# MoE phase of a one-layer encoder: all expert pairs after the first two fetch tokens by indirect gather, and the freed X and MIX memory holds a seventh set of prefetched expert weights

A Trainium2 kernel in raw Bass, reviewed for correctness before it was run.

## The reference

~~~python
import jax, jax.numpy as jnp
from jax import lax
import numpy as np
D_MODEL = 1024
BATCH = 1
SEQ = 512
DEPTH = 1
D_MIX = D_MODEL
EPS = 1e-6
GLA_HEADS = 4
GLA_DK = D_MODEL // 32
GLA_DV = D_MODEL // 16
GLA_QK = GLA_HEADS * GLA_DK
GLA_W = GLA_HEADS * GLA_DV
GLA_RANK = 16
GLA_TAU = 16.0
GLA_CHUNK = 64
FNET_GROUPS = 4
FNET_DG = D_MODEL // 16
FNET_W = FNET_GROUPS * FNET_DG
MLA_HEADS = 8
MLA_NOPE = D_MODEL // 16
MLA_ROPE = D_MODEL // 32
MLA_V = D_MODEL // 16
MLA_Q_RANK = D_MODEL // 4
MLA_KV_RANK = D_MODEL // 8
MLA_W = MLA_HEADS * MLA_V
ROPE_THETA = 10000.0
Q_BLOCK = 128
IN_SPLITS = (GLA_QK, GLA_QK, GLA_W, GLA_W, GLA_RANK, GLA_RANK, FNET_W, MLA_Q_RANK, MLA_KV_RANK, MLA_ROPE)
IN_WIDTH = GLA_QK * 2 + GLA_W * 2 + GLA_RANK * 2 + FNET_W + MLA_Q_RANK + MLA_KV_RANK + MLA_ROPE
N_GROUPS = 4
EXPERTS_PER_GROUP = 8
N_EXPERTS = N_GROUPS * EXPERTS_PER_GROUP
TOP_K = 2
D_EXPERT = D_MODEL // 4
kernel_name = "hybrid_gla_fnet_mla_hmoe_encoder"
def rms_norm(x, g):
    xf = x.astype(jnp.float32)
    y = xf * lax.rsqrt(jnp.mean(xf * xf, axis=-1, keepdims=True) + EPS)
    return (y * g.astype(jnp.float32)).astype(x.dtype)
def rope_tables(positions):
    inv = 1.0 / (ROPE_THETA ** (jnp.arange(0, MLA_ROPE, 2, dtype=jnp.float32) / MLA_ROPE))
    ang = positions.astype(jnp.float32)[..., None] * inv
    return jnp.cos(ang), jnp.sin(ang)
def apply_rope(x, cos, sin):
    x1, x2 = jnp.split(x.astype(jnp.float32), 2, axis=-1)
    return jnp.concatenate([x1 * cos - x2 * sin, x1 * sin + x2 * cos], axis=-1).astype(x.dtype)
def gla_direction(q, k, v, log_a, inclusive):
    B, S, H, dk = q.shape
    dv = v.shape[-1]
    C = GLA_CHUNK
    N = S // C
    f32 = jnp.float32
    qc = q.astype(f32).reshape(B, N, C, H, dk)
    kc = k.astype(f32).reshape(B, N, C, H, dk)
    vc = v.astype(f32).reshape(B, N, C, H, dv)
    b = jnp.cumsum(log_a.reshape(B, N, C, H, dk), axis=2)
    b_last = b[:, :, -1]
    q_dec = qc * jnp.exp(b)
    k_inv = kc * jnp.exp(-b)
    k_end = kc * jnp.exp(b_last[:, :, None] - b)
    mask = jnp.tril(jnp.ones((C, C), dtype=bool), 0 if inclusive else -1)
    att = jnp.where(mask, jnp.einsum('bnihd,bnjhd->bnhij', q_dec, k_inv), 0.0)
    o_intra = jnp.einsum('bnhij,bnjhv->bnihv', att, vc)
    kv = jnp.einsum('bnjhd,bnjhv->nbhdv', k_end, vc)
    decay = jnp.exp(b_last).transpose(1, 0, 2, 3)
    def step(state, inp):
        kv_n, dec_n = inp
        return dec_n[..., None] * state + kv_n, state
    _, s_prev = lax.scan(step, jnp.zeros((B, H, dk, dv), f32), (kv, decay))
    o_inter = jnp.einsum('bnihd,nbhdv->bnihv', q_dec, s_prev)
    return (o_intra + o_inter).reshape(B, S, H, dv)
def gla_mixer(q, k, v, g, a_f, a_b, wa_f, ba_f, wa_b, ba_b, norm_g):
    B, S, _ = q.shape
    qh = q.reshape(B, S, GLA_HEADS, GLA_DK) * (GLA_DK ** -0.5)
    kh = k.reshape(B, S, GLA_HEADS, GLA_DK)
    vh = v.reshape(B, S, GLA_HEADS, GLA_DV)
    log_af = (jax.nn.log_sigmoid((a_f @ wa_f + ba_f).astype(jnp.float32)) / GLA_TAU).reshape(B, S, GLA_HEADS, GLA_DK)
    log_ab = (jax.nn.log_sigmoid((a_b @ wa_b + ba_b).astype(jnp.float32)) / GLA_TAU).reshape(B, S, GLA_HEADS, GLA_DK)
    o_f = gla_direction(qh, kh, vh, log_af, True)
    o_b = jnp.flip(gla_direction(jnp.flip(qh, 1), jnp.flip(kh, 1), jnp.flip(vh, 1), jnp.flip(log_ab, 1), False), 1)
    o = rms_norm(o_f + o_b, norm_g).reshape(B, S, GLA_W)
    return (o * jax.nn.silu(g.astype(jnp.float32))).astype(q.dtype)
def fnet_mixer(u, w_mix):
    B, S, _ = u.shape
    uf = u.astype(jnp.float32).reshape(B, S, FNET_GROUPS, FNET_DG)
    f = jnp.fft.fft2(uf, axes=(1, 3), norm='ortho').real
    y = jnp.einsum('bsgc,gcd->bsgd', f, w_mix.astype(jnp.float32))
    return y.reshape(B, S, FNET_W).astype(u.dtype)
def mla_mixer(c_q, c_kv, k_r, cos, sin, q_norm_g, w_uq, kv_norm_g, w_ukv):
    B, S, _ = c_q.shape
    q = (rms_norm(c_q, q_norm_g) @ w_uq).reshape(B, S, MLA_HEADS, MLA_NOPE + MLA_ROPE)
    q_nope = q[..., :MLA_NOPE]
    q_rope = apply_rope(q[..., MLA_NOPE:], cos[:, :, None], sin[:, :, None])
    kv = (rms_norm(c_kv, kv_norm_g) @ w_ukv).reshape(B, S, MLA_HEADS, MLA_NOPE + MLA_V)
    k_nope = kv[..., :MLA_NOPE]
    v = kv[..., MLA_NOPE:]
    k_rope = apply_rope(k_r, cos, sin)
    scale = (MLA_NOPE + MLA_ROPE) ** -0.5
    nb = S // Q_BLOCK
    qn_blocks = q_nope.reshape(B, nb, Q_BLOCK, MLA_HEADS, MLA_NOPE).transpose(1, 0, 2, 3, 4)
    qr_blocks = q_rope.reshape(B, nb, Q_BLOCK, MLA_HEADS, MLA_ROPE).transpose(1, 0, 2, 3, 4)
    def attend(blk):
        qn, qr = blk
        s = (jnp.einsum('bqhd,bkhd->bhqk', qn, k_nope, preferred_element_type=jnp.float32)
             + jnp.einsum('bqhr,bkr->bhqk', qr, k_rope, preferred_element_type=jnp.float32)) * scale
        p = jax.nn.softmax(s, axis=-1)
        return jnp.einsum('bhqk,bkhv->bqhv', p.astype(v.dtype), v)
    o = lax.map(attend, (qn_blocks, qr_blocks))
    return o.transpose(1, 0, 2, 3, 4).reshape(B, S, MLA_W)
def hier_moe(h, w_rg, b_rg, w_re, b_re, w_gate, w_up, w_down):
    B, S, D = h.shape
    t = h.reshape(B * S, D)
    f32 = jnp.float32
    grp_p = jax.nn.softmax((t @ w_rg + b_rg).astype(f32), axis=-1)
    grp_w, grp_idx = lax.top_k(grp_p, 1)
    exp_logits = (t @ w_re + b_re).astype(f32).reshape(-1, N_GROUPS, EXPERTS_PER_GROUP)
    in_grp = jnp.einsum('tg,tge->te', jax.nn.one_hot(grp_idx[:, 0], N_GROUPS, dtype=f32), exp_logits)
    e_w, e_idx = lax.top_k(jax.nn.softmax(in_grp, axis=-1), TOP_K)
    e_w = e_w / jnp.sum(e_w, axis=-1, keepdims=True)
    expert_id = grp_idx * EXPERTS_PER_GROUP + e_idx
    combine = jnp.sum(jax.nn.one_hot(expert_id, N_EXPERTS, dtype=f32) * (grp_w * e_w)[..., None], axis=1)
    y = jnp.zeros(t.shape, f32)
    for e in range(N_EXPERTS):
        he = jax.nn.silu(t @ w_gate[e]) * (t @ w_up[e])
        y = y + combine[:, e:e + 1] * (he @ w_down[e]).astype(f32)
    return y.reshape(B, S, D).astype(h.dtype)
def setup_inputs(seed: int = 0) -> dict:
    key = jax.random.key(seed)
    ks = jax.random.split(key, 32)
    nrm = lambda k, shape, s: jax.random.normal(k, shape, jnp.float32) * s
    gain = lambda k, shape: 1.0 + 0.02 * jax.random.normal(k, shape, jnp.float32)
    L = DEPTH
    x = jax.random.normal(ks[0], (BATCH, SEQ, D_MODEL), jnp.float32)
    positions = (jnp.arange(SEQ, dtype=jnp.int32)[None, :]
                 + jax.random.randint(ks[1], (BATCH, 1), 0, 1024, dtype=jnp.int32))
    return {
        "x": x,
        "positions": positions,
        "norm1_g": gain(ks[2], (L, D_MODEL)),
        "w_in": nrm(ks[3], (L, D_MODEL, IN_WIDTH), D_MODEL ** -0.5),
        "gla_wa_f": nrm(ks[4], (L, GLA_RANK, GLA_QK), GLA_RANK ** -0.5),
        "gla_ba_f": nrm(ks[5], (L, GLA_QK), 0.1),
        "gla_wa_b": nrm(ks[6], (L, GLA_RANK, GLA_QK), GLA_RANK ** -0.5),
        "gla_ba_b": nrm(ks[7], (L, GLA_QK), 0.1),
        "gla_norm_g": gain(ks[8], (L, GLA_DV)),
        "fnet_w": nrm(ks[9], (L, FNET_GROUPS, FNET_DG, FNET_DG), FNET_DG ** -0.5),
        "mla_q_norm_g": gain(ks[10], (L, MLA_Q_RANK)),
        "mla_w_uq": nrm(ks[11], (L, MLA_Q_RANK, MLA_HEADS * (MLA_NOPE + MLA_ROPE)), MLA_Q_RANK ** -0.5),
        "mla_kv_norm_g": gain(ks[12], (L, MLA_KV_RANK)),
        "mla_w_ukv": nrm(ks[13], (L, MLA_KV_RANK, MLA_HEADS * (MLA_NOPE + MLA_V)), MLA_KV_RANK ** -0.5),
        "w_out": nrm(ks[14], (L, D_MIX, D_MODEL), D_MIX ** -0.5),
        "norm2_g": gain(ks[15], (L, D_MODEL)),
        "moe_w_rg": nrm(ks[16], (L, D_MODEL, N_GROUPS), D_MODEL ** -0.5),
        "moe_b_rg": nrm(ks[17], (L, N_GROUPS), 0.01),
        "moe_w_re": nrm(ks[18], (L, D_MODEL, N_EXPERTS), D_MODEL ** -0.5),
        "moe_b_re": nrm(ks[19], (L, N_EXPERTS), 0.01),
        "moe_w_gate": nrm(ks[20], (L, N_EXPERTS, D_MODEL, D_EXPERT), D_MODEL ** -0.5),
        "moe_w_up": nrm(ks[21], (L, N_EXPERTS, D_MODEL, D_EXPERT), D_MODEL ** -0.5),
        "moe_w_down": nrm(ks[22], (L, N_EXPERTS, D_EXPERT, D_MODEL), D_EXPERT ** -0.5),
        "final_norm_g": gain(ks[23], (D_MODEL,)),
    }
def reference(x, positions, norm1_g, w_in, gla_wa_f, gla_ba_f, gla_wa_b, gla_ba_b, gla_norm_g, fnet_w,
              mla_q_norm_g, mla_w_uq, mla_kv_norm_g, mla_w_ukv, w_out, norm2_g, moe_w_rg, moe_b_rg,
              moe_w_re, moe_b_re, moe_w_gate, moe_w_up, moe_w_down, final_norm_g):
    cos, sin = rope_tables(positions)
    split_at = [int(i) for i in np.cumsum(IN_SPLITS)[:-1]]
    for l in range(DEPTH):
        xn = rms_norm(x, norm1_g[l])
        proj = xn @ w_in[l]
        gq, gk, gv, gg, gaf, gab, fu, cq, ckv, kr = jnp.split(proj, split_at, axis=-1)
        o_gla = gla_mixer(gq, gk, gv, gg, gaf, gab, gla_wa_f[l], gla_ba_f[l], gla_wa_b[l], gla_ba_b[l], gla_norm_g[l])
        o_fnet = fnet_mixer(fu, fnet_w[l])
        o_mla = mla_mixer(cq, ckv, kr, cos, sin, mla_q_norm_g[l], mla_w_uq[l], mla_kv_norm_g[l], mla_w_ukv[l])
        x = x + jnp.concatenate([o_gla, o_fnet, o_mla], axis=-1) @ w_out[l]
        x = x + hier_moe(rms_norm(x, norm2_g[l]), moe_w_rg[l], moe_b_rg[l], moe_w_re[l], moe_b_re[l],
                         moe_w_gate[l], moe_w_up[l], moe_w_down[l])
    return rms_norm(x, final_norm_g)
_drawn_inputs = setup_inputs
def setup_inputs(seed=0):
    import zlib
    import numpy as np
    out = dict(_drawn_inputs(seed))
    spreads = {}
    factors = {'gla_ba_b': 3.368,
     'gla_norm_g': 37.336,
     'mla_q_norm_g': 5.451,
     'mla_kv_norm_g': 8.0,
     'moe_b_rg': 52.168,
     'moe_b_re': 30.048,
     'final_norm_g': 8.45,
     'gla_wa_f': 3.16,
     'gla_ba_f': 6.002,
     'gla_wa_b': 3.155,
     'norm2_g': 8.0}
    for name, (base, spread) in spreads.items():
        noise = np.random.default_rng([zlib.crc32(name.encode()), seed]).standard_normal(out[name].shape)
        drawn = base * np.exp(spread * noise) if base else spread * noise
        out[name] = __import__('jax').numpy.asarray(drawn.astype(out[name].dtype))
    for name, factor in factors.items():
        out[name] = (out[name] * factor).astype(out[name].dtype)
    return out
~~~

## The kernel before

This version passed the check below.

Parts that the change does not touch are left out, as marked.

~~~python
from contextlib import ExitStack
import numpy as np
import concourse.bass as bass
from concourse import mybir
F32 = mybir.dt.float32
I32 = mybir.dt.int32
ALU = mybir.AluOpType
ACT = mybir.ActivationFunctionType
AX = mybir.AxisListType.X
P = 128
D = 1024
S = 512
T = S // P
C = D // P
EPS = 1e-6
GQ, GK, GV, GG, GA, FU, CQ, CKV, KR, W_IN = 0, 128, 256, 512, 768, 800, 1056, 1312, 1440, 1472
GH, GDK, GDV, TAU, CHUNK = 4, 32, 64, 16.0, 64
NCH = S // CHUNK
FREQ = S // 2 + 1
MH, NOPE, ROPE, MV = 8, 64, 32, 64
QD = NOPE + ROPE
HALF = ROPE // 2
NG, EPG, NE, DE = 4, 8, 32, 256
BLOCK = 64
RING = 4
FIRST = RING + 2
TURNS = (NE - FIRST) // RING
GATHERED = (2, 3, 4)
OVB = S // BLOCK
STACK, ONE_UP, SMALL = 65, 65 + NG + NE, 65 + NG + NE + BLOCK
EMPTY = 4096.0
NBIG = -1.0e30
MAGIC = 12582912.0
TWO_PI_PARTS = (6.28125, 0.0019350051879882812, 3.019916e-07, -1.9551e-11)
def psum_plan():
    plan, fills, frees = {}, [0] * 8, [0] * 8
    def use(key, bank, readers=1, fill=1):
        fills[bank] += fill
        before = frees[bank]
        frees[bank] += readers
        plan[key] = (bank, fills[bank], before, frees[bank])
    turn = [0]
    def ring(key, readers=1):
# ... lines 44 to 83 left out
    for t in range(T):
        ring(("o", t))
    for kind, i in attention_order():
        if kind == "S":
            use(("S", i), i % 3)
        elif kind == "mT":
            use(("mT", i), (3, 4, 5, 7)[i])
        elif kind == "PT":
# ... lines 92 to 107 left out
OUT_ORDER = [("out", 0, 0), ("out", 0, 1), ("out", 1, 0), ("T", 0), ("out", 1, 1), ("Lf", 0), ("out", 2, 0),
# ... lines 109 to 111 left out
def attention_order():
    steps = []
    for i in range(T * MH + 5):
        if i < T * MH:
            steps.append(("S", i))
        if i == 2:
            steps += [("mT", c) for c in range(4)]
        if i >= 6 and i % 2 == 0:
            steps.append(("AV", (i - 6) // 2))
        if 0 <= i - 3 < T * MH:
            steps.append(("PT", i - 3))
    return steps
def picked(pair):
    return pair not in GATHERED
def picks(pair):
    return sum(picked(q) for q in range(pair + 1))
def shape_constants():
    k = np.arange(S)
# ... lines 130 to 152 left out
    rank = np.tile(np.arange(NE) - 100.0, (P, 1))
    return {"c_rank": rank.astype(f), "c_ident": np.eye(P, dtype=f), "c_dft": dft.astype(f), "c_chan": chan.astype(f),
            "c_mask": mask.astype(np.int32), "c_tri": tri.astype(f), "c_small": small.astype(f)}
def encoder_kernel(nc, d, out):
    ctx = ExitStack()
    with ctx:
        def sb(name, shape, dt=F32):
            return ctx.enter_context(nc.sbuf_tensor(name, shape, dt))
        def sem(name):
            return ctx.enter_context(nc.semaphore(name))
        PLAN, FILLS, FREES = psum_plan()
        x_v = d["x"].rearrange("b (t p) n -> p (b t) n", p=P)
        out_v = out.rearrange("b (t p) n -> p (b t) n", p=P)
        w_in_v = d["w_in"][0].rearrange("(p c) n -> p c n", c=C)
        w_out_v = d["w_out"][0].rearrange("(c p) n -> p c n", c=C)
        w_gate_v = d["moe_w_gate"][0].rearrange("e (p c) n -> e p (c n)", c=C)
        w_up_v = d["moe_w_up"][0].rearrange("e (p c) n -> e p (c n)", c=C)
        w_down_v = d["moe_w_down"][0].rearrange("e (c p) n -> e p c n", c=2)
        x2_d = nc.dram_tensor("x2_scratch", (S, D), F32, kind="Internal").ap()
        list_d = nc.dram_tensor("list_scratch", (NE * S, 1), F32, kind="Internal").ap()
        y_d = nc.dram_tensor("y_scratch", (2 * S, D), F32, kind="Internal").ap()
        x2_rows = x2_d.rearrange("t (h n) -> (t h) n", h=2)
        y_rows = y_d.rearrange("t (h n) -> (t h) n", h=2)
        X = sb("X", [P, T, D])
        MIX = sb("MIX", [P, T, D])
        XT = sb("XT", [P, C * S])
        WO = sb("WO", [P, C * D])
        EW = sb("EW", [P, RING, 3, C * DE])
        G = sb("G", [P, 5632])
        ident = sb("ident", [P, P])
        mask = sb("mask", [P, 2, P], I32)
        tri = sb("tri", [P, 2, P])
        small = sb("small", [P, SMALL])
        pos1 = sb("pos1", [P, T, NE])
        rank = sb("rank", [P, NE])
        wr = sb("wr", [P, C, 64])
        rbias = sb("rbias", [P, NG + NE])
# ... lines 190 to 201 left out
        def view(region, start, shape):
            n = 1
            for s in shape:
                n *= s
            ap = region[:, start:start + n]
            if len(shape) == 1:
                return ap
            names = "abcd"[:len(shape)]
            return ap.rearrange(f"p ({' '.join(names)}) -> p {' '.join(names)}",
                                **{k: s for k, s in zip(names[1:], shape[1:])})
        xnT = view(XT, 0, (C, S))
        att = view(XT, 0, (T, GH, P))
        kend_tok = view(XT, 2048, (2, T, P))
        state = view(XT, 3072, (2, NCH, GDV))
        wof = WO[:, :]
        dft = view(WO, 0, (2, T, FREQ))
        AB = view(WO, 4096, (2, 2, S))
        gexp = view(WO, 6144, (2, 2, S))
        q_diag = view(WO, 0, (2, T, GH, P))
        state_diag = view(WO, 4096, (2, NCH, GH, GDV))
        osq = view(XT, 2048, (T, GH * GDV))
        w_out_sb = view(WO, 0, (C, D))
        ew01 = EW[:, 0:2].rearrange("p r w n -> p (r w n)")
        ew23 = EW[:, 2:4].rearrange("p r w n -> p (r w n)")
        w_in_sb = view(ew01, 0, (C, W_IN))
        qT = view(ew01, 0, (MH, S))
        kT = view(ew01, 4096, (MH, S))
        V = view(ew01, 8192, (T, MH * MV))
# ... lines 230 to 262 left out
        held = sb("held", [P, 2])
        g2b = view(G, 4608, (D,))
        sqj = view(G, 3584, (D,))
        tot = sb("tot", [P, 2, NCH])
        dec = sb("dec", [P, 2, NCH])
        xeT = view(WO, 6144, (2, C, P))
        sel = view(G, 4608, (2, T, 2, BLOCK))
        sel0 = view(G, 2560, (T, 2, BLOCK))
        Y = view(G, 2560, (2, 512))
        hs = view(G, 3584, (2, P))
        hg = view(G, 3840, (2, P))
        hT = view(G, 4096, (2, 2, BLOCK))
        gfb = view(XT, 0, (D,))
        xg = [G[:, 2048:2560], G[:, 4608:5120]]
        gu_at = [EW[:, s, 0:2].rearrange("p w n -> p (w n)") for s in range(RING)]
        gu_at += [WO[:, 0:2 * C * DE], XT[:, 0:2 * C * DE]]
        dn_at = [EW[:, s, 2] for s in range(RING)] + [WO[:, 2 * C * DE:3 * C * DE], G[:, 0:C * DE]]
        lg = view(G, 0, (T, NG + NE))
        rt = view(G, 160, (T, 14, NE))
        mska = view(G, 2048, (T, NE))
        oh = view(G, 2176, (T, 2, NE))
        lst = G[0:NE, 2432:2560]
        rn2 = view(G, 3080, (T, 8))
        lv = view(G, 4352, (3, NE))
        lf = view(G, 3120, (2, P))
        ovl = view(G, 4448, (4,))
        ov_g = sb("ov_g", [P, 1], I32)
        ov_s = sb("ov_s", [P, 1], I32)
        junk = XT
        ywide = EW[:, :].rearrange("p r w n -> p (r w n)")
        ypair = view(ywide, 0, (T, 2, D))
        banks = [ctx.enter_context(nc.psum_tensor(f"bank{b}", [P, 512], F32)) for b in range(8)]
# ... lines 295 to 342 left out
        x2_ready = sem("x2_ready")
        x2_stored = sem("x2_stored")
        logit_ready = sem("logit_ready")
        rexp_ready = sem("rexp_ready")
# ... lines 347 to 355 left out
        sel_ready = sem("sel_ready")
        gu_landed = [sem(f"gu_landed{s}") for s in range(FIRST)]
        dn_landed = [sem(f"dn_landed{s}") for s in range(FIRST)]
        xe_full = sem("xe_full")
        xe_ready = sem("xe_ready")
        gu_full = sem("gu_full")
        silu_done = sem("silu_done")
        hg_ready = sem("hg_ready")
        hT_full = sem("hT_full")
        hT_ready = sem("hT_ready")
        y_full = sem("y_full")
        y_ready = sem("y_ready")
        y_stored = [sem(f"y_stored{s}") for s in range(2)]
        ov_w = sem("ov_w")
        ov_list = sem("ov_list")
        ov_idx = sem("ov_idx")
        ov_x = sem("ov_x")
        ov_xt = sem("ov_xt")
        ov_xc = sem("ov_xc")
        ov_gu = sem("ov_gu")
        ov_silu = sem("ov_silu")
        ov_hg = sem("ov_hg")
        ov_hT = sem("ov_hT")
        ov_hc = sem("ov_hc")
        ov_y = sem("ov_y")
        ov_yc = sem("ov_yc")
        ov_stored = sem("ov_stored")
        moe_done = sem("moe_done")
        pair_landed = [[sem(f"pair_landed{t}_{r}") for r in range(2)] for t in range(T)]
        root_ready = sem("root_ready")
        out_ready = sem("out_ready")
        out_stored = sem("out_stored")
        def open_bank(key):
            b, _, before, _ = PLAN[key]
            if before:
                nc.tensor.wait_ge(bank_free[b], before)
            return banks[b]
        def close_bank(ins, key):
            ins.then_inc(bank_full[PLAN[key][0]], 1)
        def filled(eng, key):
            b, full, _, _ = PLAN[key]
            eng.wait_ge(bank_full[b], full)
            return banks[b]
        def free_bank(ins, key):
            ins.then_inc(bank_free[PLAN[key][0]], 1)
# ... lines 401 to 410 left out
        N_CONSTS = 12
        block = ctx.enter_context(nc.Block())
        @block.sync
        def _(sp):
            sp.dma_start(small[:, :], d["c_small"]).then_inc(first_landed, 16)
            sp.dma_start(posi[:, :],
                         d["positions"].rearrange("b (t p) -> p (b t)", p=P),
                         allow_slow_non_contiguous=True).then_inc(first_landed, 16)
            sp.dma_start(ident[:, :], d["c_ident"]).then_inc(first_landed, 16)
            sp.dma_start(gain1[:, :], d["norm1_g"][0].rearrange("(p c) -> p c", c=C)).then_inc(first_landed, 16)
# ... lines 421 to 460 left out
            sp.dma_start(w_out_sb[:, C // 2:], w_out_v[:, C // 2:]).then_inc(wout_landed, 16)
            def load_gate_up(place, e):
                one = isinstance(e, int)
                for w, src in enumerate((w_gate_v, w_up_v)):
                    sp.dma_start(gu_at[place][:, w * C * DE:(w + 1) * C * DE],
                                 src[e] if one else src[e].rearrange("e p n -> p (e n)")).then_inc(gu_landed[place], 16)
            def load_down(place, e):
                one = isinstance(e, int)
                sp.dma_start(dn_at[place].rearrange("p (c n) -> p c n", c=2),
                             w_down_v[e] if one else w_down_v[e].rearrange("e p c n -> p (e c) n")).then_inc(dn_landed[place], 16)
            for h in range(MH):
                drained(sp, ("qT", h))
            for s in (2, 3):
                load_gate_up(s, s)
                load_down(s, s)
            for t in range(T):
                drained(sp, ("O", t))
            for s in (0, 1):
                load_gate_up(s, s)
                load_down(s, s)
            for t in range(T):
                if t == T - 1:
                    for u in range(T):
                        for n in range(2):
                            drained(sp, ("out", u, n))
                    load_gate_up(RING, RING)
                    load_down(RING, RING)
                sp.wait_ge(x2_ready, t + 1)
                sp.dma_start(x2_d[t * P:(t + 1) * P, :], MIX[:, t, :]).then_inc(x2_stored, 16)
            for t in range(T):
                drained(sp, ("Lf", t))
            load_gate_up(RING + 1, RING + 1)
            sp.wait_ge(scattered, 16 * 2 * T)
            for i in range(2):
                sp.dma_start(lst[:, i * BLOCK:(i + 1) * BLOCK],
                             list_d.rearrange("(e s) o -> e (s o)", e=NE)[:, 0:BLOCK]).then_inc(list_loaded, 16)
            sp.wait_ge(idx_ready, 1)
            load_down(RING + 1, RING + 1)
            for s in range(RING):
                sp.wait_ge(gu_full, s + 1)
                load_gate_up(s, FIRST + s)
                sp.wait_ge(y_full, s + 1)
                load_down(s, FIRST + s)
            with sp.Fori(1, TURNS) as i:
                for s in range(RING):
                    e = i * RING + (FIRST + s)
                    sp.wait_ge(gu_full, i * RING + (FIRST + s - RING + 1))
                    load_gate_up(s, bass.ds(e, 1))
                    sp.wait_ge(y_full, i * RING + (FIRST + s - RING + 1))
                    load_down(s, bass.ds(e, 1))
            for e in range(FIRST + TURNS * RING, NE):
                sp.wait_ge(gu_full, e - RING + 1)
                load_gate_up((e - FIRST) % RING, e)
                sp.wait_ge(y_full, e - RING + 1)
                load_down((e - FIRST) % RING, e)
            sp.dma_start(gfb, d["final_norm_g"].partition_broadcast(P)).then_inc(gf_landed, 16)
            sp.wait_ge(nmax_ready, 1)
            sp.wait_ge(y_full, NE)
            with sp.If(sp.value_load(nmax[0:1, 0:1]) > BLOCK):
                with sp.Fori(0, NE) as e:
                    with sp.Fori(0, OVB) as k:
                        for q in range(2):
                            sp.wait_ge(held_done, e * (OVB * 3) + k * 3 + 1)
                            sp.dma_start(ovl[q * BLOCK:(q + 1) * BLOCK, 0:1],
                                         list_d[bass.ds(e * S + k * BLOCK, BLOCK), :]).then_inc(ov_list, 16)
                        for w, src in enumerate((w_gate_v, w_up_v)):
                            sp.wait_ge(ov_y, e * OVB + k + 1)
                            sp.dma_start(EW[:, 0, w], src[bass.ds(e, 1)].rearrange("e p n -> p (e n)")).then_inc(ov_w, 16)
                        sp.dma_start(EW[:, 0, 2].rearrange("p (c n) -> p c n", c=2),
                                     w_down_v[bass.ds(e, 1)].rearrange("e p c n -> p (e c) n")).then_inc(ov_w, 16)
            sp.wait_ge(moe_done, 1)
            for t in range(T):
# ... lines 533 to 539 left out
        def _(pe):
            pe.wait_ge(first_landed, 64)
            for t in range(T):
                pe.wait_ge(xn_ready, t + 1)
                for c in range(C):
                    if t == 0:
                        open_bank(("xT", c))
                    mm = pe.transpose(banks[PLAN[("xT", c)][0]][:, t * P:(t + 1) * P], MIX[:, t, c:D:C], ident[:, :])
                    if t == T - 1:
                        close_bank(mm, ("xT", c))
# ... lines 550 to 738 left out
            for step in OUT_ORDER:
# ... lines 740 to 768 left out
                elif kind == "pick":
# ... lines 770 to 773 left out
                    for c in range(C):
# ... lines 775 to 777 left out
                        if t == T - 1 and c % 4 == 3:
                            mm.then_inc(xe_full, 1)
                else:
                    pe.wait_ge(picks_ready, t + 1)
# ... lines 782 to 801 left out
            def gate_up(place, par, buf):
                bank = banks[2 + par]
                wv = gu_at[place].rearrange("p (w c n) -> p w c n", w=2, c=C)
                for c in range(C):
                    for m in range(2):
# ... lines 807 to 812 left out
            def down(place, par):
                bank = banks[4 + par]
                wv = dn_at[place].rearrange("p (c n) -> p c n", c=2)
                for m in range(2):
                    for q in range(2):
                        mm = pe.matmul(bank[BLOCK * q:BLOCK * (q + 1), :], hT[:, par, m, :],
                                       wv[:, m, q * 512:(q + 1) * 512], start=(m == 0), stop=(m == 1))
                return mm
            def expert(e, r, pick, turns, place, loads, prev, prev_loads):
                known = isinstance(e, int)
                par = r % 2
                pe.wait_ge(gu_landed[place], loads * 32)
                pe.wait_ge(xe_ready, e + (2 - par))
                if not (known and e < 2):
                    pe.wait_ge(hg_ready, e - 1)
                gate_up(place, par, r // 2).then_inc(gu_full, 1)
                if known and e == 0:
                    pe.wait_ge(list_loaded, 32)
                    ps = open_bank("listT")
                    close_bank(pe.transpose(ps[:, 0:NE], lst, ident[0:NE, 0:NE]), "listT")
                if not (known and e >= NE - 2):
                    pe.wait_ge(xe_ready, e + 1)
                    if pick:
                        pe.wait_ge(sel_ready, turns)
                        select(par, 1 - r // 2).then_inc(xe_full, 1)
                    else:
                        pe.wait_ge(xg_landed[par], turns * 16)
                        tokens(par, par).then_inc(xe_full, 1)
                if not (known and e < 1):
                    last_down(e - 1, prev, prev_loads, 1 - par)
                pe.wait_ge(hg_ready, e + 1)
                if not (known and e < 2):
                    pe.wait_ge(hT_ready, e - 1)
                if known and e == 0:
                    drained(pe, "listT")
                transpose_h(par).then_inc(hT_full, 1)
            def last_down(e, place, loads, par):
                pe.wait_ge(dn_landed[place], loads * 16)
                pe.wait_ge(hT_ready, e + 1)
                if not (isinstance(e, int) and e < 2):
                    pe.wait_ge(y_ready, e - 1)
                down(place, par).then_inc(y_full, 1)
            def place(e):
                return (e, 1) if e < FIRST else ((e - FIRST) % RING, (e - FIRST) // RING + 2)
            def known_expert(e):
                nxt = e // 2 + 1
                expert(e, e % 4, picked(nxt), picks(nxt) + T - 1 if picked(nxt) else nxt + 1 - picks(nxt), *place(e), *place(e - 1))
            drained(pe, "count")
            for t in range(T):
                drained(pe, ("pos", t))
                drained(pe, ("L", t))
            for e in range(FIRST + RING):
                known_expert(e)
            with pe.Fori(1, TURNS) as i:
                for s in range(RING):
                    e = FIRST + s
                    expert(i * RING + e, e % 4, True, i * (RING // 2) + (picks(e // 2 + 1) + T - 1),
                           s, i + 2, (s - 1) % RING, i + (2 if s else 1))
            for e in range(FIRST + TURNS * RING, NE):
                known_expert(e)
            last_down(NE - 1, *place(NE - 1), (NE - 1) % 2)
            pe.wait_ge(nmax_ready, 1)
            pe.wait_ge(y_ready, NE)
            with pe.If(pe.value_load(nmax[0:1, 0:1]) > BLOCK):
                pe.nop().then_inc(ov_y, 1)
                with pe.Fori(0, NE * OVB) as n:
                    pe.wait_ge(ov_x, n * 16 + 16)
                    tokens(0, 0).then_inc(ov_xt, 1)
                    pe.wait_ge(ov_w, n * 48 + 48)
                    pe.wait_ge(ov_xc, n + 1)
                    gate_up(0, 0, 0).then_inc(ov_gu, 1)
                    pe.wait_ge(ov_hg, n + 1)
                    transpose_h(0).then_inc(ov_hT, 1)
                    pe.wait_ge(ov_hc, n + 1)
                    down(0, 0).then_inc(ov_y, 1)
        @block.scalar
        def _(act):
# ... lines 890 to 1010 left out
            for step in OUT_ORDER:
                kind, t = step[0:2]
                if kind == "out":
                    n = step[2]
                    drained(act, step)
# ... lines 1016 to 1018 left out
                    if n == 1:
                        root_guess(rn2[:, t, 2:3], rn2[:, t, 1:2])
                elif kind == "T":
                    for q in range(1 if t == T - 1 else 2):
                        ps = filled(act, ("x2T", t, q))
                        free_bank(act.activation(xnT[:, 4 * q:4 * q + 4, t * P:(t + 1) * P],
                                                 ps[:, :].rearrange("p (c n) -> p c n", c=4), ACT.Copy), ("x2T", t, q))
                elif kind == "Lf":
                    ps = filled(act, step)
                    if t >= 2:
                        act.wait_ge(bank_full[PLAN[("L", t - 2)][0]], PLAN[("L", t - 2)][1])
                    free_bank(act.activation(lf[:, t % 2], ps[:, 0:P], ACT.Copy), step)
                elif kind == "pos":
                    act.wait_ge(logit_ready, 2 * t + 1)
                    act.activation(rt[:, t, 1, 0:NG], lg[:, t, 0:NG], ACT.Exp, bias=rt[:, t, 0, 3:4],
# ... lines 1034 to 1036 left out
            act.preload_act_table_set("silu_and_others")
            def expert(e, slot):
                act.wait_ge(gu_full, e + 1)
                if not (isinstance(e, int) and e < 2):
                    act.wait_ge(hg_ready, e - 1)
                act.activation(hs[:, slot % 2], banks[2 + slot % 2][:, 0:P], ACT.Silu).then_inc(silu_done, 1)
# ... lines 1043 to 1045 left out
            def copy_tokens(k, half, buf, pick):
                act.wait_ge(xe_full, k + 1)
                if pick:
                    ins = act.activation(xeT[:, buf, 4 * half:4 * half + 4],
                                         banks[half][:, :].rearrange("p (j s) -> p j s", j=4), ACT.Copy)
                else:
                    ins = copy_gathered(buf, half)
                ins.then_inc(xe_ready, 1)
            for half in range(2):
                copy_tokens(half, half, 0, True)
            def step(e, s, pick):
                expert(e, s)
                if not (isinstance(e, int) and e >= NE - 2):
                    copy_tokens(e + 2, s % 2, 1 - s // 2, pick)
            for e in range(2 * RING):
                step(e, e % RING, picked(e // 2 + 1))
            with act.Fori(2, NE // RING - 1) as i:
                for s in range(RING):
                    step(i * RING + s, s, True)
            for e in range(NE - RING, NE):
                step(e, e % RING, picked(e // 2 + 1))
            act.wait_ge(nmax_ready, 1)
            act.wait_ge(y_ready, NE)
            with act.If(act.value_load(nmax[0:1, 0:1]) > BLOCK):
                with act.Fori(0, NE * OVB) as n:
                    act.wait_ge(ov_xt, n + 1)
                    copy_gathered(0, 0).then_inc(ov_xc, 1)
                    act.wait_ge(ov_gu, n + 1)
                    act.activation(hs[:, 0], banks[2][:, 0:P], ACT.Silu).then_inc(ov_silu, 1)
            act.preload_act_table_set("natural_log_exp_and_others")
            for t in range(T):
                act.wait_ge(x3_ready, t + 1)
                act.activation(sqj, X[:, t, :], ACT.Square, accum_out=stat[:, 48 + t:49 + t]).then_inc(squares_ready, 1)
                act.wait_ge(squares_ready, SQ3 + t + 1)
                root_guess(stat[:, 56 + t:57 + t], stat[:, 52 + t:53 + t])
        @block.vector
        def _(dve):
# ... lines 1083 to 1087 left out
            def refine(guess, var, tmp, count=None):
                dve.wait_ge(guess_ready, count or norms[0])
                link(dve.tensor_tensor(tmp, guess, guess, ALU.mult))
                link(dve.scalar_tensor_tensor(tmp, tmp, -0.5, var, ALU.mult, ALU.mult))
# ... lines 1092 to 1105 left out
            for t in range(T):
                for u in ((0, 1) if t == 0 else (t + 1,) if t < T - 1 else ()):
                    dve.wait_ge(squares_ready, u + 1)
                    variance(stat[:, 4 + u:5 + u], stat[:, u:u + 1], D)
                    dve.wait_ge(var_ready, norms[0])
                refine(stat[:, 8 + t:9 + t], stat[:, 4 + t:5 + t], stat[:, 12 + t:13 + t], t + 1)
                dve.wait_ge(x_landed[t], 16)
                dve.tensor_scalar(MIX[:, t, :], X[:, t, :], stat[:, 8 + t:9 + t], None, ALU.mult).then_inc(xn_ready, 1)
            for c in range(1, C, 2):
                ps = filled(dve, ("xT", c))
# ... lines 1116 to 1237 left out
            for i in range(T * MH + 6):
                if i < T * MH:
                    ps = filled(dve, ("S", i))
                    dve.tensor_reduce(nm[:, i:i + 1], ps[:, :], AX, ALU.max, negate=True).then_inc(neg_max, 1)
                if 1 <= i <= T * MH:
                    normalise(i - 1)
# ... lines 1244 to 1253 left out
            def first_max(vals, k, t, r, onehot, m):
# ... lines 1255 to 1259 left out
                return dve.tensor_scalar(onehot, a, b, None, ALU.is_equal)
            def choose(first, buf):
                e = slice(first, first + 2) if isinstance(first, int) else bass.ds(first, 2)
                dve.tensor_tensor(sel[:, buf], pos1[:, :, e].unsqueeze(3).to_broadcast([P, T, 2, BLOCK]),
                                  small[:, ONE_UP:].unsqueeze(1).unsqueeze(1).to_broadcast([P, T, 2, BLOCK]),
                                  ALU.is_equal).then_inc(sel_ready, 1)
            for step in OUT_ORDER:
# ... lines 1267 to 1294 left out
                elif kind == "L":
# ... lines 1296 to 1299 left out
                    ohg, l32 = rt[:, t, 2, 0:NG], rt[:, t, 4]
                    dve.tensor_reduce(sc[:, 3:4], lg[:, t, 0:NG], AX, ALU.max, negate=True).then_inc(logit_ready, 1)
                    link(first_max(lg[:, t, 0:NG], NG, t, 3, ohg, sc[:, 2:3]))
                    link(dve.tensor_scalar(ohg, ohg, -NBIG, NBIG, ALU.mult, ALU.add))
# ... lines 1304 to 1310 left out
                    dve.tensor_tensor(sc[:, 5:6], sc[:, 7:8], sc[:, 6:7], ALU.subtract).then_inc(logit_ready, 1)
                elif kind == "pos":
                    ps = filled(dve, step)
                    link(dve.scalar_tensor_tensor(pos1[:, t], ps[:, 0:NE], 1.0, mska[:, t], ALU.add, ALU.mult))
# ... lines 1315 to 1331 left out
            dve.tensor_copy(nmax[:, :], lv[:, 0, 0:1]).then_inc(nmax_ready, 1)
            choose(2, 1)
            ps = filled(dve, "listT")
            dve.wait_ge(nmax_ready, 1)
# ... lines 1336 to 1341 left out
            def gated(e, slot):
                dve.wait_ge(silu_done, e + 1)
                if not (isinstance(e, int) and e < 2):
                    dve.wait_ge(hT_full, e - 1)
                dve.tensor_tensor(hg[:, slot % 2], hs[:, slot % 2], banks[2 + slot % 2][:, P:2 * P],
                                  ALU.mult).then_inc(hg_ready, 1)
            def copy_h(e, slot):
                dve.wait_ge(hT_full, e + 1)
                if not (isinstance(e, int) and e < 2):
                    dve.wait_ge(y_full, e - 1)
                dve.tensor_copy(hT[:, slot % 2].rearrange("p m s -> p (m s)"),
                                banks[6 + slot % 2][:, 0:P]).then_inc(hT_ready, 1)
            def copy_y(e, turn2, slot):
                dve.wait_ge(y_full, e + 1)
                if not (isinstance(e, int) and e < 2):
                    dve.wait_ge(y_stored[slot % 2], turn2 * 16)
                dve.tensor_copy(Y[:, slot % 2], banks[4 + slot % 2][:, :]).then_inc(y_ready, 1)
            def step(e, turn, s):
                known = isinstance(e, int)
                gated(e, s)
                if not (known and e < 1):
                    copy_y(e - 1, turn * (RING // 2) + (s - 1) // 2, (s - 1) % RING)
                copy_h(e, s)
                if s % 2 == 0 and not (known and (e + 4 >= NE or not picked(e // 2 + 2))):
                    dve.wait_ge(xe_full, e + 2)
                    choose(e + 4, s // 2)
            for e in range(2 * RING):
                step(e, e // RING, e % RING)
            with dve.Fori(2, NE // RING - 1) as i:
                for s in range(RING):
                    step(i * RING + s, i, s)
            for e in range(NE - RING, NE):
                step(e, NE // RING - 1, e % RING)
            copy_y(NE - 1, (NE - 1) // 2, RING - 1)
            dve.wait_ge(nmax_ready, 1)
            with dve.If(dve.value_load(nmax[0:1, 0:1]) > BLOCK):
                with dve.Fori(0, NE * OVB) as n:
                    dve.wait_ge(ov_list, n * 32 + 32)
                    dve.tensor_scalar(ovl[:, 1:2], ovl[:, 0:1], float(S), -2.0 * S, ALU.is_ge, ALU.mult).then_inc(ov_tmp, 1)
                    dve.tensor_scalar(ovl[:, 2:3], ovl[:, 0:1], 2.0, small[:, 40:41], ALU.mult, ALU.add).then_inc(ov_tmp, 1)
                    dve.wait_ge(ov_tmp, n * 2 + 2)
# ... lines 1383 to 1391 left out
                dve.wait_ge(squares_ready, SQ3 + t + 1)
                variance(stat[:, 52 + t:53 + t], stat[:, 48 + t:49 + t], D)
                dve.wait_ge(var_ready, norms[0])
            def root(t):
                dve.wait_ge(guess_ready, norms[0])
                guess, tmp = stat[:, 56 + t:57 + t], stat[:, 60 + t:61 + t]
                link(dve.tensor_tensor(tmp, guess, guess, ALU.mult))
                link(dve.scalar_tensor_tensor(tmp, tmp, -0.5, stat[:, 52 + t:53 + t], ALU.mult, ALU.mult))
                dve.scalar_tensor_tensor(guess, tmp, 1.5, guess, ALU.add, ALU.mult).then_inc(root_ready, 1)
            def finish(t):
                dve.wait_ge(root_ready, t + 1)
                dve.scalar_tensor_tensor(X[:, t, :], X[:, t, :], stat[:, 56 + t:57 + t], gfb,
                                         ALU.mult, ALU.mult).then_inc(out_ready, 1)
            dve.wait_ge(gf_landed, 16)
            for t in range(T):
                dve.wait_ge(pair_landed[t][0], 16)
                link(dve.scalar_tensor_tensor(X[:, t, :], ypair[:, t, 0], wts[:, t, 0:1], X[:, t, :], ALU.mult, ALU.add))
                if t >= 1:
                    mean_square(t - 1)
                dve.wait_ge(pair_landed[t][1], 16)
                dve.scalar_tensor_tensor(X[:, t, :], ypair[:, t, 1], wts[:, t, 1:2], X[:, t, :],
                                         ALU.mult, ALU.add).then_inc(x3_ready, 1)
                if t >= 1:
                    root(t - 1)
                    finish(t - 1)
            mean_square(T - 1)
            root(T - 1)
            finish(T - 1)
        @block.gpsimd
        def _(pool):
            link = linker(pool, pool_chain)
# ... lines 1423 to 1458 left out
            for i in range(4):
                drained(pool, ("AB", i))
            pool.memset(WO[:, 0:4096], 0.0).then_inc(diag_zero, 1)
            for t in range(T):
                drained(pool, ("fy", t))
            for dd in range(2):
                drained(pool, ("kendT", dd))
            pool.memset(WO[:, 4096:], 0.0).then_inc(diag_zero, 1)
            for t in range(T):
                drained(pool, ("o", t))
            pool.tensor_tensor(MIX[:, :, 0:256], MIX[:, :, 0:256], vg[:, :, 256:512], ALU.mult).then_inc(gla_out, 1)
            pool.wait_ge(list_filled, 16)
            for t in range(T):
                pool.wait_ge(dest_ready, t + 1)
                for r in range(2):
                    pool.indirect_dma_start(list_d, bass.IndirectOffsetOnAxis(ap=dest[:, t, r:r + 1], axis=0),
                                            small[:, 41 + 2 * t + r:42 + 2 * t + r], None,
                                            bounds_check=NE * S - 1, oob_is_err=False).then_inc(scattered, 16)
            pool.wait_ge(idx_ready, 1)
            def scatter(e):
                pool.wait_ge(y_ready, e + 1)
                pool.indirect_dma_start(y_rows, bass.IndirectOffsetOnAxis(ap=sidx[:, e:e + 1], axis=0),
                                        Y[:, e % 2], None,
                                        bounds_check=4 * S - 1, oob_is_err=False).then_inc(y_stored[e % 2], 16)
            def gather(e):
                if e >= 2 * GATHERED[0] + 2:
                    pool.wait_ge(xe_full, e - 1)
                pool.indirect_dma_start(xg[e % 2], None, x2_rows,
                                        bass.IndirectOffsetOnAxis(ap=gidx[:, e:e + 1], axis=0),
                                        bounds_check=2 * S - 1, oob_is_err=False).then_inc(xg_landed[e % 2], 16)
            pool.wait_ge(x2_stored, 16 * T)
            gathers = list(range(2 * GATHERED[0], 2 * GATHERED[-1] + 2))
            for e in gathers[:2]:
# ... lines 1492 to 1499 left out
            with pool.If(pool.value_load(nmax[0:1, 0:1]) > BLOCK):
                with pool.Fori(0, NE * OVB) as n:
# ... lines 1502 to 1504 left out
                    pool.indirect_dma_start(xg[0], None, x2_rows,
                                            bass.IndirectOffsetOnAxis(ap=ov_g[:, 0:1], axis=0),
                                            bounds_check=2 * S - 1, oob_is_err=False).then_inc(ov_x, 16)
                    pool.wait_ge(held_done, n * 3 + 2)
                    pool.wait_ge(ov_yc, n + 1)
                    hold()
                    pool.indirect_dma_start(y_rows, bass.IndirectOffsetOnAxis(ap=ov_s[:, 0:1], axis=0),
                                            Y[:, 0], None,
                                            bounds_check=4 * S - 1, oob_is_err=False).then_inc(ov_stored, 16)
                    pool.wait_ge(held_done, n * 3 + 3)
                    pool.wait_ge(ov_stored, n * 16 + 16)
# ... lines 1516 to 1518 left out
_INS = ["x", "positions", "norm1_g", "w_in", "gla_wa_f", "gla_ba_f", "gla_wa_b", "gla_ba_b", "gla_norm_g", "fnet_w",
        "mla_q_norm_g", "mla_w_uq", "mla_kv_norm_g", "mla_w_ukv", "w_out", "norm2_g", "moe_w_rg", "moe_b_rg",
        "moe_w_re", "moe_b_re", "moe_w_gate", "moe_w_up", "moe_w_down", "final_norm_g"]
def kernel(**inputs):
# ... lines 1523 to 1530 left out
    for name, a in given.items():
        arrays[f"in_{name}"] = a
        aps[name] = nc.dram_tensor(f"in_{name}", a.shape, _mybir.dt.from_np(a.dtype), kind="ExternalInput").ap()
    out = nc.dram_tensor("out_0", (1, S, D), F32, kind="ExternalOutput").ap()
# ... lines 1535 to 1537 left out
~~~

## The change

The change widens the weight prefetch of the expert loop from six to seven experts. Gate and up weights of expert 6 go into `X`, whose residual is spilled to a DRAM scratch and loaded back before the final sum, and its down weights go into the first half of `MIX`. To free `MIX` early, pairs 5 to 15, like pairs 2 to 4 before, take their tokens by indirect gather from `x2_scratch` instead of one-hot selection. The SP load order is also re-staggered, so that the gate/up load of expert e is issued ahead of the down load of expert e-1.

~~~diff
--- before.py
+++ after.py
@@ -22,11 +22,11 @@
 HALF = ROPE // 2
 NG, EPG, NE, DE = 4, 8, 32, 256
 BLOCK = 64
 RING = 4
-FIRST = RING + 2
+FIRST = RING + 3
 TURNS = (NE - FIRST) // RING
-GATHERED = (2, 3, 4)
+GATHERED = tuple(range(2, NE // 2))
 OVB = S // BLOCK
 STACK, ONE_UP, SMALL = 65, 65 + NG + NE, 65 + NG + NE + BLOCK
 EMPTY = 4096.0
 NBIG = -1.0e30
@@ -170,8 +170,9 @@
         w_down_v = d["moe_w_down"][0].rearrange("e (c p) n -> e p c n", c=2)
         x2_d = nc.dram_tensor("x2_scratch", (S, D), F32, kind="Internal").ap()
         list_d = nc.dram_tensor("list_scratch", (NE * S, 1), F32, kind="Internal").ap()
         y_d = nc.dram_tensor("y_scratch", (2 * S, D), F32, kind="Internal").ap()
+        xres_d = nc.dram_tensor("xres_scratch", (S, D), F32, kind="Internal").ap()
         x2_rows = x2_d.rearrange("t (h n) -> (t h) n", h=2)
         y_rows = y_d.rearrange("t (h n) -> (t h) n", h=2)
         X = sb("X", [P, T, D])
         MIX = sb("MIX", [P, T, D])
@@ -274,10 +275,11 @@
         hT = view(G, 4096, (2, 2, BLOCK))
         gfb = view(XT, 0, (D,))
         xg = [G[:, 2048:2560], G[:, 4608:5120]]
         gu_at = [EW[:, s, 0:2].rearrange("p w n -> p (w n)") for s in range(RING)]
-        gu_at += [WO[:, 0:2 * C * DE], XT[:, 0:2 * C * DE]]
-        dn_at = [EW[:, s, 2] for s in range(RING)] + [WO[:, 2 * C * DE:3 * C * DE], G[:, 0:C * DE]]
+        gu_at += [WO[:, 0:2 * C * DE], XT[:, 0:2 * C * DE], X[:, :, :].rearrange("p t n -> p (t n)")]
+        dn_at = [EW[:, s, 2] for s in range(RING)] + [WO[:, 2 * C * DE:3 * C * DE], G[:, 0:C * DE],
+                                                      MIX[:, 0:2, :].rearrange("p t n -> p (t n)")]
         lg = view(G, 0, (T, NG + NE))
         rt = view(G, 160, (T, 14, NE))
         mska = view(G, 2048, (T, NE))
         oh = view(G, 2176, (T, 2, NE))
@@ -381,8 +383,10 @@
         ov_yc = sem("ov_yc")
         ov_stored = sem("ov_stored")
         moe_done = sem("moe_done")
         pair_landed = [[sem(f"pair_landed{t}_{r}") for r in range(2)] for t in range(T)]
+        x_spilled = sem("x_spilled")
+        x_back = [sem(f"x_back{t}") for t in range(T)]
         root_ready = sem("root_ready")
         out_ready = sem("out_ready")
         out_stored = sem("out_stored")
         def open_bank(key):
@@ -486,34 +490,54 @@
                     load_gate_up(RING, RING)
                     load_down(RING, RING)
                 sp.wait_ge(x2_ready, t + 1)
                 sp.dma_start(x2_d[t * P:(t + 1) * P, :], MIX[:, t, :]).then_inc(x2_stored, 16)
+                sp.dma_start(xres_d[t * P:(t + 1) * P, :], X[:, t, :]).then_inc(x_spilled, 16)
             for t in range(T):
                 drained(sp, ("Lf", t))
             load_gate_up(RING + 1, RING + 1)
+            sp.wait_ge(x_spilled, 16 * T)
+            load_gate_up(RING + 2, RING + 2)
             sp.wait_ge(scattered, 16 * 2 * T)
             for i in range(2):
                 sp.dma_start(lst[:, i * BLOCK:(i + 1) * BLOCK],
                              list_d.rearrange("(e s) o -> e (s o)", e=NE)[:, 0:BLOCK]).then_inc(list_loaded, 16)
+            sp.wait_ge(gu_full, 1)
+            load_gate_up(0, FIRST)
             sp.wait_ge(idx_ready, 1)
             load_down(RING + 1, RING + 1)
-            for s in range(RING):
-                sp.wait_ge(gu_full, s + 1)
-                load_gate_up(s, FIRST + s)
-                sp.wait_ge(y_full, s + 1)
-                load_down(s, FIRST + s)
-            with sp.Fori(1, TURNS) as i:
+            sp.wait_ge(gu_full, 2)
+            load_gate_up(1, FIRST + 1)
+            sp.wait_ge(xe_full, 4)
+            sp.wait_ge(x2_stored, 16 * T)
+            load_down(RING + 2, RING + 2)
+            sp.wait_ge(y_full, 1)
+            load_down(0, FIRST)
+            for e in range(FIRST + 2, FIRST + 2 * RING):
+                was = e - RING if e >= FIRST + RING else e - FIRST
+                sp.wait_ge(gu_full, was + 1)
+                load_gate_up((e - FIRST) % RING, e)
+                was = e - 1 - RING if e - 1 >= FIRST + RING else e - 1 - FIRST
+                sp.wait_ge(y_full, was + 1)
+                load_down((e - 1 - FIRST) % RING, e - 1)
+            with sp.Fori(2, TURNS) as i:
                 for s in range(RING):
                     e = i * RING + (FIRST + s)
                     sp.wait_ge(gu_full, i * RING + (FIRST + s - RING + 1))
                     load_gate_up(s, bass.ds(e, 1))
-                    sp.wait_ge(y_full, i * RING + (FIRST + s - RING + 1))
-                    load_down(s, bass.ds(e, 1))
-            for e in range(FIRST + TURNS * RING, NE):
+                    e = i * RING + (FIRST + s - 1)
+                    sp.wait_ge(y_full, i * RING + (FIRST + s - RING))
+                    load_down((s - 1) % RING, bass.ds(e, 1))
+            last = FIRST + TURNS * RING
+            for e in range(last, NE):
                 sp.wait_ge(gu_full, e - RING + 1)
                 load_gate_up((e - FIRST) % RING, e)
-                sp.wait_ge(y_full, e - RING + 1)
-                load_down((e - FIRST) % RING, e)
+                sp.wait_ge(y_full, e - RING)
+                load_down((e - 1 - FIRST) % RING, e - 1)
+            sp.wait_ge(y_full, NE - RING)
+            load_down((NE - 1 - FIRST) % RING, NE - 1)
+            for t in range(T):
+                sp.dma_start(X[:, t, :], xres_d[t * P:(t + 1) * P, :]).then_inc(x_back[t], 16)
             sp.dma_start(gfb, d["final_norm_g"].partition_broadcast(P)).then_inc(gf_landed, 16)
             sp.wait_ge(nmax_ready, 1)
             sp.wait_ge(y_full, NE)
             with sp.If(sp.value_load(nmax[0:1, 0:1]) > BLOCK):
@@ -862,14 +886,15 @@
                 drained(pe, ("pos", t))
                 drained(pe, ("L", t))
             for e in range(FIRST + RING):
                 known_expert(e)
-            with pe.Fori(1, TURNS) as i:
+            with pe.Fori(1, TURNS - 1) as i:
                 for s in range(RING):
                     e = FIRST + s
-                    expert(i * RING + e, e % 4, True, i * (RING // 2) + (picks(e // 2 + 1) + T - 1),
+                    nxt = e // 2 + 1
+                    expert(i * RING + e, e % 4, False, i * (RING // 2) + (nxt + 1 - picks(nxt)),
                            s, i + 2, (s - 1) % RING, i + (2 if s else 1))
-            for e in range(FIRST + TURNS * RING, NE):
+            for e in range(FIRST + (TURNS - 1) * RING, NE):
                 known_expert(e)
             last_down(NE - 1, *place(NE - 1), (NE - 1) % 2)
             pe.wait_ge(nmax_ready, 1)
             pe.wait_ge(y_ready, NE)
@@ -1060,9 +1085,9 @@
             for e in range(2 * RING):
                 step(e, e % RING, picked(e // 2 + 1))
             with act.Fori(2, NE // RING - 1) as i:
                 for s in range(RING):
-                    step(i * RING + s, s, True)
+                    step(i * RING + s, s, False)
             for e in range(NE - RING, NE):
                 step(e, e % RING, picked(e // 2 + 1))
             act.wait_ge(nmax_ready, 1)
             act.wait_ge(y_ready, NE)
@@ -1361,11 +1386,8 @@
                 gated(e, s)
                 if not (known and e < 1):
                     copy_y(e - 1, turn * (RING // 2) + (s - 1) // 2, (s - 1) % RING)
                 copy_h(e, s)
-                if s % 2 == 0 and not (known and (e + 4 >= NE or not picked(e // 2 + 2))):
-                    dve.wait_ge(xe_full, e + 2)
-                    choose(e + 4, s // 2)
             for e in range(2 * RING):
                 step(e, e // RING, e % RING)
             with dve.Fori(2, NE // RING - 1) as i:
                 for s in range(RING):
@@ -1403,8 +1425,9 @@
                 dve.scalar_tensor_tensor(X[:, t, :], X[:, t, :], stat[:, 56 + t:57 + t], gfb,
                                          ALU.mult, ALU.mult).then_inc(out_ready, 1)
             dve.wait_ge(gf_landed, 16)
             for t in range(T):
+                dve.wait_ge(x_back[t], 16)
                 dve.wait_ge(pair_landed[t][0], 16)
                 link(dve.scalar_tensor_tensor(X[:, t, :], ypair[:, t, 0], wts[:, t, 0:1], X[:, t, :], ALU.mult, ALU.add))
                 if t >= 1:
                     mean_square(t - 1)
~~~

## The check

The check is the build for the chip, then a run in the instruction-level simulator with its race detector on. The run must end, and the outputs must be finite and agree with the reference within bounds. The ways it can end:

A. it passes
B. a data race: two accesses to the same memory (SBUF, PSUM or DRAM) that nothing orders, a PSUM bank conflict among them
C. a semaphore race: a wait that different increments can meet, or an increment or clear that is not ordered with a wait and can change what the wait sees
D. deadlock or hang: instructions wait on each other for ever, whether the build finds the cycle, the simulator stops, or the run times out
E. NaN or inf turns up in an output or on the way
F. wrong values: finite, but they differ from the reference by more than the check allows
G. a read of memory that was never written or still holds another tile's data, or an access out of bounds
H. the build refuses the kernel: no space, an operand or instruction that the hardware rules do not allow, or a check of the builder such as low-precision accumulation
I. the chip stops the program with an error

## The review, before the run

**Constants.** `FIRST` = 7, `TURNS` = 25 // 4 = 6, `last` = 31. Pairs 0 and 1 are picked; gathers cover experts 4 to 31.

**X as weight space.**
- The spill follows `sp.wait_ge(x2_ready, t + 1)`. The visible code indicates that the MIX write behind `x2_ready` comes after the residual add and ACT's squares of X.
- The overwrite follows `sp.wait_ge(x_spilled, 16 * T)`, which is the full total of four DMAs.
- PE reads the weights in expert 6, so that read ends at `gu_full` 7. The reload comes after SP has waited for `gu_full` 28 and `y_full` 28.
- DVE takes `x_back[t]`, one semaphore per tile, before its first update of X.
- Sizes agree: 4 x 1024 = 2 x 8 x 256.

**MIX[:, 0:2] as down weights (2048 floats).**
- The remaining readers are the `x2_d` store, the transposes and the selections. SP waits `x2_stored` 64 and `xe_full` 4.
- `xe_full` gets 2 from the pick steps, then one per expert. Four therefore means that expert 1 has finished the last selection of pair 1.
- Gathered pairs read DRAM, not MIX.

**SP load order.**
- Gate/up: 7 and 8 early, 9–14 in the Python loop, 15–30 in `Fori(2, 6)`, then 31.
- Down: 6 and 7, then 8–13, 14–29, 30 and 31. Each is loaded once.
- Reuse: e=11 waits `gu_full` 8 (expert 7, slot 0). At i=2, s=0, expert 15 waits 12 (expert 11). Down 14 goes to slot 3 and waits `y_full` 11 (expert 10). Down 31 waits 28 (expert 27). All match.
- No cycle appears. `gu_full` 1 needs only early weights and `xe_ready` 2, and the `lst` loads are issued before that wait. `y_full` for e-5 comes inside PE's expert e-4, after that expert's gate_up.

**PE loop.**
- Known experts are 0–10, `Fori(1, 5)` covers 11–26, and known ones cover 27–31. The symbolic body therefore never reaches experts 30 and 31, which must skip the token fetch.
- Load count is `i + 2`; expert 31 gives (0, 8), and slot 0 is loaded for 0, 7, 11, 15, 19, 23, 27 and 31, eight times.
- The gather wait becomes `2i + nxt - 1`. At expert 11 (nxt 6) it is 5. At expert 29 it is 14, and 14 gathers exist per parity.

**Gather buffers.**
- `gather(e)` waits `xe_full` e-1, the count reached when PE has transposed expert e-2 out of the same `xg[e % 2]`. The next landing cannot mix with an outstanding `xg_landed` wait.
- `xg[1]` is G[4608:5120], which is selection buffer 0. The only remaining `choose(2, 1)` writes buffer 1 at 5120:5632. Removing the later `choose` calls removes a conflict.
- In the expert loop `sel_ready` is needed only at 5 (four first-pair selections plus one).

**ACT and DVE.**
- ACT uses pick only for e = 0 and 1. `picked(16)` is true, but experts 30 and 31 skip the copy.
- `xeT` alternates by pair, and each copy follows `gu_full` e+1.
- The remaining DVE steps keep their own waits on `silu_done`, `hT_full`, `y_full` and `y_stored`.

**Empty slots.** The overflow formula indicates that list value 4096 maps beyond `bounds_check`, so a row keeps stale data. The earlier version already handled this for six experts. Later gathers leave old tokens or the same old finite bytes, and the scatter drops those rows.

**Overflow branch.** It uses EW slot 0 and `xg[0]` after all experts have finished, and does not touch X. The early reload is harmless there.

**DMA ordering.** The Trainium skill's DMA page says that sharing a queue does not order two transfers. Each new dependency here uses a full completion count or a consumer's semaphore.

**Least trusted place.** The omitted Pool lines between `for e in gathers[:2]:` and the overflow `If` must interleave 26 more gathers with 32 scatters. If written from `gathers`, `gather(e + 6)` after `scatter(e)` waits for expert e+2's transposes, which precede the down matmul that `scatter(e + 1)` needs; that is free of deadlock. `gidx` must also hold all 32 columns. Twelve more hardware semaphores look affordable.

Chances: A 82%, B 5%, C 2%, D 5%, E 1%, F 2%, G 1%, H 2%, I 0%.

Forecast: A

## The result

The version passed the check. It also gave the right result on a Trainium2 chip.

## An earlier try

An earlier version of this change deadlocked:

~~~text
DeadlockException: Deadlock detected!
simulate(): machine quiescent with 13 timeline(s) still parked — deadlock:
  core 0 I-2146: parked on DeviceAcquire { device: Engine { engine: PE, component: WAIT_STAGE }, role: OTHER, parts: DeviceParts { mask: 65535, mode: 0 } }
  core 0 I-2146: parked on SemWait { wait: SyncWait { sync_type: semaphore, id: 178, ant_name: Some("xg_landed0"), wait_mode: sem_ge_reg, wait_value: None, wait_reg: Some("PE_tmp_2143") }, receive_overhead_ns: 29 }
  core 0 I-2147: parked on DeviceAcquire { device: Engine { engine: PE, component: WAIT_STAGE }, role: OTHER, parts: DeviceParts { mask: 65535, mode: 0 } }
  core 0 I-2148: parked on DeviceAcquire { device: Engine { engine: PE, component: WAIT_STAGE }, role: OTHER, parts: DeviceParts { mask: 65535, mode: 0 } }
  core 0 I-2149: parked on DeviceAcquire { device: Engine { engine: PE, component: WAIT_STAGE }, role: OTHER, parts: DeviceParts { mask: 65535, mode: 0 } }
  core 0 I-2152: parked on DeviceAcquire { device: Engine { engine: PE, component: WAIT_STAGE }, role: OTHER, parts: DeviceParts { mask: 65535, mode: 0 } }
[cut]
~~~

From that version to this one:

~~~diff
--- before.py
+++ after.py
@@ -881,25 +881,25 @@
             def known_expert(e):
                 nxt = e // 2 + 1
                 expert(e, e % 4, picked(nxt), picks(nxt) + T - 1 if picked(nxt) else nxt + 1 - picks(nxt), *place(e), *place(e - 1))
             drained(pe, "count")
             for t in range(T):
                 drained(pe, ("pos", t))
                 drained(pe, ("L", t))
             for e in range(FIRST + RING):
                 known_expert(e)
-            with pe.Fori(1, TURNS) as i:
+            with pe.Fori(1, TURNS - 1) as i:
                 for s in range(RING):
                     e = FIRST + s
                     nxt = e // 2 + 1
                     expert(i * RING + e, e % 4, False, i * (RING // 2) + (nxt + 1 - picks(nxt)),
                            s, i + 2, (s - 1) % RING, i + (2 if s else 1))
-            for e in range(FIRST + TURNS * RING, NE):
+            for e in range(FIRST + (TURNS - 1) * RING, NE):
                 known_expert(e)
             last_down(NE - 1, *place(NE - 1), (NE - 1) % 2)
             pe.wait_ge(nmax_ready, 1)
             pe.wait_ge(y_ready, NE)
             with pe.If(pe.value_load(nmax[0:1, 0:1]) > BLOCK):
                 pe.nop().then_inc(ov_y, 1)
                 with pe.Fori(0, NE * OVB) as n:
                     pe.wait_ge(ov_x, n * 16 + 16)
                     tokens(0, 0).then_inc(ov_xt, 1)
~~~

## Which parts matter

Each of these was run through the same check:

- the change without its part at lines 490 to 493 (from `for t in range(T):`) of the kernel before: deadlocked ("DeadlockException: Deadlock detected! / simulate(): machine quiescent with 5 timeline(s) still parked — deadlock: /   core 0 I-1793: parked on SemWait { wait: SyncWait { sync_type: semaphore, id: 187, ant_name: Some("gu_landed6"), wait_mode: sem_ge_imm, wait_value: Some(32), wait_reg: None }, receive_overhead_ns: 12 }")
- the change without its part at lines 497 to 515 (from `sp.wait_ge(idx_ready, 1)`) of the kernel before: deadlocked ("DeadlockException: Deadlock detected! / simulate(): machine quiescent with 5 timeline(s) still parked — deadlock: /   core 0 I-1827: parked on SemWait { wait: SyncWait { sync_type: semaphore, id: 194, ant_name: Some("dn_landed6"), wait_mode: sem_ge_imm, wait_value: Some(16), wait_reg: None }, receive_overhead_ns: 12 }")

## Why

**Where the PE loop stops (decided by the earlier try).** The token fetch stands under `if not (known and e >= NE - 2):`, so it is skipped only where `known` is true, and `known` is true only for a Python integer. Experts 30 and 31 must therefore stay outside `pe.Fori`.

Before the change, `FIRST` was 6, so `pe.Fori(1, TURNS)` covered experts 10 to 29. With `FIRST` = 7 and `TURNS` still 6, the same bounds cover 11 to 30.

The earlier try kept those bounds. In trip i = 5, s = 3, the body runs expert 30. There the base `e` is 10, `nxt` is 6 and `picks(nxt)` is 2, so `turns` is 10 + 5 = 15. PE then waits for `xg_landed[0]` to reach 240.

Gathers cover experts 4 to 31, fourteen per parity, so the semaphore stops at 224. In code order the wait stands before the `last_down` and `transpose_h` in expert 30's body, and no further gather exists to satisfy it. The parked `xg_landed0` wait with `sem_ge_reg` fits a wait inside the runtime loop; its value is not printed. It is a missing increment and not a cycle.

`pe.Fori(1, TURNS - 1)` ends at expert 26. Experts 27 to 31 go through `known_expert`, whose `place` gives the same load counts: (0, 7) for 27 and (0, 8) for 31.

**Expert 6's weights.** PE waits for `gu_landed[6]` ≥ 32 at the head of expert 6. The only producer is `load_gate_up(RING + 2, RING + 2)`, which SP issues earlier, just after the `x_spilled` wait. Without that part, PE parks on `gu_landed6` at 32.

Its `dn_landed[6]` ≥ 16 stands in `last_down`, inside expert 7's body. The only producer is `load_down(RING + 2, RING + 2)`. Without the second part, PE parks on `dn_landed6` at 16. Both runs show the loads are needed; neither isolates the waits in front of them.

**X.** Four spills share `x_spilled`, and SP waits for the whole total, 64, before overwriting X. The reload follows `sp.wait_ge(y_full, NE - RING)`, long after expert 6 was used. `x_back[t]` is one semaphore per tile.

**MIX.** `sp.wait_ge(xe_full, 4)` counts two pick increments and those of experts 0 and 1, the last selections. Waiting for 3 would let the weights land under expert 1's selection (not run).

**The staggered loads.** For experts 7 to 10, the first to reuse a slot, gate/up of e waits `gu_full` e-6 and down of e waits `y_full` e-6. From expert 11 on, gate/up of e waits `gu_full` e-3 and down of e waits `y_full` e-3, so down of e-1 waits `y_full` e-4. PE's expert e-4 raises `gu_full` to e-3 after its `gate_up`, and `y_full` to e-4 in the `last_down` of expert e-5 that its body runs, so SP needs nothing later than that body. The slots agree: expert 14's down goes to slot 3 after `y_full` 11, the end of expert 10.

**Selection memory.** `sel[:, 0]` is G[4608:5120], the same bytes as `xg[1]`. In DVE's symbolic loop the old `choose(e + 4, s // 2)` would still run and write under the gathers. Its removal closes this (not run).

**Not settled.** The Pool lines that spread 28 gathers among the scatters are left out; the pass and the chip run are what vouches for them. Whether the inputs took the overflow branch is not shown.

## On a chip

This version did give the right result on a Trainium2 chip, which one simulator pass alone would not establish. The DMA page of the Trainium skill says a transfer's engines finish independently and that only the full count means the data has landed. The code waits for 64 on the shared `x_spilled` and for 16 on each `x_back[t]`, but one chip run does not try every completion order, and a run through the overflow branch is not shown.

## The review in hindsight

The forecast was right. The deciding step was "The symbolic body therefore never reaches experts 30 and 31, which must skip the token fetch": that is the loop bound the earlier try had wrong. The review did not work out what would happen there otherwise, 15 gathers awaited against 14 issued, though it had the 14.

Two details are flawed. "At expert 11 (nxt 6) it is 5" mixes two meanings: in `2i + nxt - 1` the code's `nxt` for i = 1, s = 0 is 4, and 6 is the absolute pair. The value 5 is correct.

"Twelve more hardware semaphores" is a miscount. The change adds `x_spilled`, four of `x_back`, and one each of `gu_landed` and `dn_landed`, seven in all. The conclusion stands.

The Pool interleaving was a fair choice for least trust, since its lines are left out.

## What to carry to other kernels

When a constant shifts the start of a software-pipelined loop, recompute the last index that the runtime loop reaches. Special cases guarded by "index is known" silently vanish inside a symbolic body, so check that every iteration that needs such a case stays outside it. For the last trip, compare each computed wait value with the total number of increments that will ever be issued. When a buffer gains another use as weight space, check that its load exists, and that it is ordered after every reader of the old contents, DMA stores included.
